# A change to a kernel

A Trainium2 kernel in Tile. Each change is traced through the code before it is run; then its result is given, and at the end why.

## The inputs

From the reference program:

~~~python
D_MODEL = 2048
BATCH = 1
SEQ = 256
DEPTH = 2
N_META = 16
ATTN_HEADS = 16
ATTN_HEAD_DIM = 64
ATTN_WIDTH = ATTN_HEADS * ATTN_HEAD_DIM
Q_BLOCK = 128
CONV_WIDTH = D_MODEL - ATTN_WIDTH
CONV_K = 3
PROJ_WIDTH = 3 * ATTN_WIDTH + ATTN_HEADS + 3 * CONV_WIDTH
S5_GROUP = 16
S5_GROUPS = D_MODEL // S5_GROUP
S5_STATE = 64
S5_MIN_DECAY = 1e-4
S5_DT_MIN = 1e-3
S5_DT_MAX = 1e-1
FFN_HIDDEN = int(math.ceil(8 * D_MODEL / 3 / 256) * 256)
NORM_EPS = 1e-6
N_EVEN = (DEPTH + 1) // 2
N_ODD = DEPTH // 2
kernel_name = "fox_shortconv_s5_hybrid_trunk"
_drawn_inputs = setup_inputs
def setup_inputs(seed: int = 0) -> dict:
    key = jax.random.key(seed)
    ks = jax.random.split(key, 24)
    f32 = jnp.float32
    D = D_MODEL
    def nrm(k, shape, scale):
        return jax.random.normal(k, shape, f32) * scale
    x = nrm(ks[0], (BATCH, SEQ, D), 1.0)
    meta_tokens = nrm(ks[1], (N_META, D), 1.0)
    norm_g = 1.0 + nrm(ks[2], (DEPTH, 4, D), 0.02)
    ab_w_in = nrm(ks[3], (N_EVEN, D, PROJ_WIDTH), D ** -0.5)
    ab_b_f = 3.0 + nrm(ks[4], (N_EVEN, ATTN_HEADS), 0.5)
    ab_conv_w = nrm(ks[5], (N_EVEN, CONV_K, CONV_WIDTH), CONV_K ** -0.5)
    ab_conv_b = nrm(ks[6], (N_EVEN, CONV_WIDTH), 0.02)
    ab_w_o = nrm(ks[7], (N_EVEN, D, D), D ** -0.5)
    s5_a_re = -0.5 + nrm(ks[8], (N_ODD, S5_GROUPS, S5_STATE), 0.01)
    s5_a_im = (jnp.pi * jnp.arange(S5_STATE, dtype=f32))[None, None, :] + nrm(ks[9], (N_ODD, S5_GROUPS, S5_STATE), 0.01)
    s5_log_step = jax.random.uniform(ks[10], (N_ODD, S5_GROUPS), f32, math.log(S5_DT_MIN), math.log(S5_DT_MAX))
    s5_b_re = nrm(ks[11], (N_ODD, S5_GROUPS, S5_STATE, S5_GROUP), (2 * S5_GROUP) ** -0.5)
    s5_b_im = nrm(ks[12], (N_ODD, S5_GROUPS, S5_STATE, S5_GROUP), (2 * S5_GROUP) ** -0.5)
    s5_c_re = nrm(ks[13], (N_ODD, S5_GROUPS, S5_GROUP, S5_STATE), (2 * S5_STATE) ** -0.5)
    s5_c_im = nrm(ks[14], (N_ODD, S5_GROUPS, S5_GROUP, S5_STATE), (2 * S5_STATE) ** -0.5)
    s5_d = nrm(ks[15], (N_ODD, D), 1.0)
    s5_w_glu1 = nrm(ks[16], (N_ODD, D, D), D ** -0.5)
    s5_w_glu2 = nrm(ks[17], (N_ODD, D, D), D ** -0.5)
    ffn_w_gate = nrm(ks[18], (DEPTH, D, FFN_HIDDEN), D ** -0.5)
    ffn_w_up = nrm(ks[19], (DEPTH, D, FFN_HIDDEN), D ** -0.5)
    ffn_w_down = nrm(ks[20], (DEPTH, FFN_HIDDEN, D), FFN_HIDDEN ** -0.5)
    return {"x": x, "meta_tokens": meta_tokens, "norm_g": norm_g,
            "ab_w_in": ab_w_in, "ab_b_f": ab_b_f, "ab_conv_w": ab_conv_w, "ab_conv_b": ab_conv_b, "ab_w_o": ab_w_o,
            "s5_a_re": s5_a_re, "s5_a_im": s5_a_im, "s5_log_step": s5_log_step,
            "s5_b_re": s5_b_re, "s5_b_im": s5_b_im, "s5_c_re": s5_c_re, "s5_c_im": s5_c_im,
            "s5_d": s5_d, "s5_w_glu1": s5_w_glu1, "s5_w_glu2": s5_w_glu2,
            "ffn_w_gate": ffn_w_gate, "ffn_w_up": ffn_w_up, "ffn_w_down": ffn_w_down}
def setup_inputs(seed=0):
    import zlib
    import numpy as np
    out = dict(_drawn_inputs(seed))
    spreads = {}
    factors = {'ab_conv_b': 3.06,
     's5_a_re': 200.0,
     's5_a_im': 38.712,
     's5_log_step': 41.824,
     's5_b_re': 53.968,
     's5_b_im': 53.928,
     's5_c_re': 53.544,
     's5_c_im': 53.76}
    for name, (base, spread) in spreads.items():
        noise = np.random.default_rng([zlib.crc32(name.encode()), seed]).standard_normal(out[name].shape)
        drawn = base * np.exp(spread * noise) if base else spread * noise
        out[name] = __import__('jax').numpy.asarray(drawn.astype(out[name].dtype))
    for name, factor in factors.items():
        out[name] = (out[name] * factor).astype(out[name].dtype)
    return out
~~~

## The kernel

This version passes the check below. Parts that the changes do not touch are left out, as marked.

~~~python
import math
from collections import deque
from contextlib import ExitStack
import concourse.bass as bass
import concourse.tile as tile
from concourse import mybir
from concourse.masks import make_identity
from concourse._compat import with_exitstack
F32 = mybir.dt.float32
F32R = mybir.dt.float32r
BF16 = mybir.dt.bfloat16
I32 = mybir.dt.int32
# ... lines 13 to 15 left out
PSUM = bass.MemoryType.PSUM
DRAM = bass.MemoryType.DRAM
P = 128
D = 2048
KT = D // P
NMETA = 16
NREAL = 256
NT = NMETA + NREAL
HEADS = 16
# ... lines 25 to 31 left out
PAIRS = 64
# ... lines 33 to 55 left out
class Weights:
    def __init__(self, nc, raws, parts):
        self.nc, self.raws, self.parts = nc, raws, parts
        self.plan = []
        self.raw, self.split = {}, {}
        self.nd = self.nh = self.nl = self.at = 0
        self.ahead = SA
    def add(self, src, shape):
        self.plan.append((src, shape))
# ... lines 65 to 76 left out
        t = self.raws.tile([P, CHUNK], F32, tag="raw", name=f"raw{i}")
# ... lines 78 to 83 left out
        self.raw[i] = t
# ... lines 85 to 89 left out
    def _lo(self, i):
        n = math.prod(self.plan[i][1])
        raw, hi = self.raw.pop(i), self.split[i][0]
        lo = self.parts.tile([P, CHUNK], F32R, tag="wlo", name=f"wlo{i}")
        self.nc.vector.tensor_tensor(lo[:, :n], raw[:, :n], hi[:, :n].bitcast(F32), op=ALU.subtract)
# ... lines 95 to 125 left out
):
    nc = tc.nc
    const = ctx.enter_context(tc.tile_pool(name="const", bufs=1))
    keep = ctx.enter_context(tc.tile_pool(name="keep", bufs=1))
    raws = ctx.enter_context(tc.tile_pool(name="raws", bufs=RB))
    parts = ctx.enter_context(tc.tile_pool(name="parts", bufs=WB))
    tmp = ctx.enter_context(tc.tile_pool(name="tmp", bufs=2))
    tiny = ctx.enter_context(tc.tile_pool(name="tiny", bufs=1))
    dram = ctx.enter_context(tc.tile_pool(name="dram", bufs=1, space=DRAM))
    ctx.enter_context(tc.manual_schedule())
    W = Weights(nc, raws, parts)
    def rows(w):
        return w.rearrange("(k p) c -> p k c", p=P)
    w_in = rows(ab_w_in[0])
    def three(base, j, k0):
        v = w_in[:, k0:k0 + 2, base:base + 3 * WIDTH].rearrange("p k (g c) -> p k g c", g=3)
        return v[:, :, :, j * P:(j + 1) * P]
    QKV, BCX = 0, 3 * WIDTH + HEADS
    for c in range(8):
        W.add(three(QKV, 0, 2 * c), (2, 3, P))
    W.add(w_in[:, :, 3 * WIDTH:BCX], (KT, HEADS))
    def tiles3(base, j):
        for g in range(3):
            c0 = base + g * WIDTH + j * P
            for k0 in (0, 8):
                W.add(w_in[:, k0:k0 + 8, c0:c0 + P], (8, P))
    IN_BLOCKS = [b for j in range(6) for b in ((BCX, j), (QKV, j + 1))] + [(QKV, 7), (BCX, 6), (BCX, 7)]
    for base, j in IN_BLOCKS:
        tiles3(base, j)
    def plan_cols(w, kts, c0, n, step=2):
        for k0 in range(kts[0], kts[1], step):
            k1 = min(k0 + step, kts[1])
            W.add(rows(w)[:, k0:k1, c0:c0 + n], (k1 - k0, n))
    for b in range(4):
        plan_cols(ab_w_o[0], (0, KT), b * 512, 512)
    def hidden_blocks(t0, t1):
        return [(a, min(a + 3, t1)) for a in range(t0, t1, 3)]
    def plan_ffn(l):
        for t0, t1 in THIRDS:
            for a, b in hidden_blocks(t0, t1):
                for k0 in range(0, KT, 2):
                    for w in (ffn_w_gate[l], ffn_w_up[l]):
                        W.add(rows(w)[:, k0:k0 + 2, a * P:b * P], (2, (b - a) * P))
            for o in range(4):
                plan_cols(ffn_w_down[l], (t0, t1), o * 512, 512)
    plan_ffn(0)
    GLU_ORDER = [(c, i) for c in range(6) for i in range(2)] + [(6, 0), (7, 0), (6, 1), (7, 1)]
    for a, b in GLU_BLOCKS:
        for c, i in GLU_ORDER:
            W.add(rows((s5_w_glu2, s5_w_glu1)[i][0])[:, 2 * c:2 * c + 2, a * P:b * P], (2, (b - a) * P))
    plan_ffn(1)
    ident = const.tile([P, P], F32, name="ident")
    make_identity(nc, ident)
    mean_w = const.tile([P, P], F32, name="mean_w")
    nc.vector.memset(mean_w, 1.0 / D)
    ones_w = const.tile([P, P], F32, name="ones_w")
    nc.vector.memset(ones_w, 1.0)
    ew = tiny.tile([P, 2], F32, name="ew")
    eps_t, warm_t = ew[:, 0:1], ew[:, 1:2]
    nc.vector.memset(eps_t, EPS)
    hT = keep.tile([P, KT, NT], F32, name="hT")
    xh = keep.tile([P, KT, NT], F32R, name="xh")
    xl = keep.tile([P, KT, NT], F32R, name="xl")
    m = keep.tile([P, KT, NT], F32, name="m")
    m_flat = m.rearrange("p k c -> p (k c)")
    mn = m_flat[:, :2 * D].rearrange("p (a d) -> p a d", a=2)
    act_scope = ExitStack()
    actp = act_scope.enter_context(tc.tile_pool(name="actp", bufs=1))
    ah = actp.tile([P, KT, NT], F32R, name="ah")
    al = actp.tile([P, KT, NT], F32R, name="al")
    a_scope = ExitStack()
    ap1 = a_scope.enter_context(tc.tile_pool(name="ap1", bufs=1))
    ap2 = a_scope.enter_context(tc.tile_pool(name="ap2", bufs=2))
    load_scope = ExitStack()
    ld = load_scope.enter_context(tc.tile_pool(name="ld", bufs=1))
    gn = ld.tile([P, P], F32, name="gn")
    cn = ld.tile([64, P], F32, name="cn")
    nc.scalar.dma_start(out=gn, in_=norm_g.rearrange("i j (k p) -> (i j k) p", p=P))
    def load_x(c0, c1):
        nc.sync.dma_start(out=mn[:, :, c0:c1], in_=x[0].rearrange("(a p) d -> p a d", p=P)[:, :, c0:c1])
    mt = ld.tile([NMETA, D], F32, name="mt")
    nc.sync.dma_start(out=mt, in_=meta_tokens)
    load_x(0, 128)
    nc.scalar.dma_start(out=cn[0:24, :], in_=ab_conv_w[0].rearrange("j (k p) -> (j k) p", p=P))
    nc.scalar.dma_start(out=cn[24:32, :], in_=ab_conv_b[0].rearrange("(k p) -> k p", p=P))
# ... lines 211 to 220 stand in the diff
    load_x(128, 512)
    W.dma(2)
    load_x(512, 1024)
    W.dma(3)
    load_x(1024, 1536)
    W.dma(4)
    load_x(1536, 2048)
    pt = aux()
    nc.tensor.transpose(pt[:, :P], gn, ident)
    nc.vector.tensor_copy(gT, pt[:, :P])
    pt = aux()
    nc.tensor.transpose(pt[:, :32], cn[:32, :], ident[:32, :32])
    nc.vector.tensor_copy(cT, pt[:, :32])
    def gcol(i, j, k):
        c = (i * 4 + j) * KT + k
        return gT[:, c:c + 1]
    def mm3(ps, hi, lo, bh, bl, first, last):
        nc.tensor.matmul(ps, hi, bh, start=first, stop=False)
        nc.tensor.matmul(ps, hi, bl, start=False, stop=False)
        nc.tensor.matmul(ps, lo, bh, start=False, stop=last)
    class Squares:
        def __init__(self, n, direct=2, cols=NT):
            self.n, self.i, self.direct, self.cols = n, 0, direct, cols
            self.acc, self.rest = None, []
        def add(self, src, eng=None):
            eng = eng or nc.gpsimd
            sq = tmp.tile([P, NT], F32, tag="sq", name="sq", bufs=6)
            nc.scalar.activation(sq[:, :self.cols], src, AF.Square)
            if self.i == 0:
                self.acc = tmp.tile([P, NT], F32, tag="sqacc", name="sqacc")
                eng.tensor_copy(self.acc[:, :self.cols], sq[:, :self.cols])
            elif self.i < self.n - self.direct:
                eng.tensor_tensor(self.acc[:, :self.cols], self.acc[:, :self.cols], sq[:, :self.cols], op=ALU.add)
            else:
                self.rest.append(sq)
            self.i += 1
        def root(self, ps):
            parts_ = self.rest[:1] + [self.acc] + self.rest[1:] if self.direct > 1 else [self.acc] + self.rest
            blocks = token_blocks(self.cols)
            nb = len(blocks)
            for i, t in enumerate(parts_):
                for b, (b0, b1, _) in enumerate(blocks):
                    nc.tensor.matmul(ps[:, b:b + 1], t[:, b0:b1], mean_w[:, :1], start=(i == 0 and b == 0),
                                     stop=(i == len(parts_) - 1), skip_group_check=True)
            v = self.v = tmp.tile([P, 4], F32, tag="rv", name="rv")
            nc.scalar.activation(v[:, :nb], ps[:, :nb], AF.Sqrt, bias=eps_t)
            nc.vector.reciprocal(v[:, :nb], v[:, :nb])
        def spread(self, po):
            for b, (b0, b1, k0) in enumerate(token_blocks(self.cols)):
                nc.tensor.matmul(po[:, b0 + k0:b1], self.v[:, b:b + 1].to_broadcast([P, P]), ident[:, k0:], start=True, stop=True)
            return po
        def rsqrt(self, new_bank, tag, in_psum=False):
            self.root(new_bank())
            po = self.spread(new_bank())
            if in_psum:
                return po
            r = tmp.tile([P, NT], F32, tag=tag, name=tag)
            nc.scalar.copy(r[:, :self.cols], po[:, :self.cols])
            return r
    def token_blocks(cols):
        return [(0, 128, 0), (128, 256, 0), (144, 272, 112)][:3 if cols == NT else 2]
    def block(outs, chunks, kt_of, x_h, x_l, total, done, tick):
        seen = 0
        for _ in range(chunks):
            hi, lo = W.next()
            nk = hi.shape[1]
            for o, ps in enumerate(outs):
                for k in range(nk):
                    kt = seen + k
                    cs = slice(o * P, (o + 1) * P)
                    mm3(ps, hi[:, k, cs], lo[:, k, cs], x_h[:, kt_of + kt], x_l[:, kt_of + kt], kt == 0, kt == total - 1)
                if seen + nk == total:
                    done(o)
            seen += nk
            tick()
    def block3(done):
        for o in range(3):
            ps = bank()[:, :NT]
            for k0 in (0, 8):
                hi, lo = W.next()
                for k in range(8):
                    mm3(ps, hi[:, k], lo[:, k], xh[:, k0 + k], xl[:, k0 + k], k0 + k == 0, k0 + k == KT - 1)
                if k0:
                    done(o, ps)
                tick()
    queues = [deque() for _ in range(3)]
    def tick():
        for q in queues:
            if q:
                for f in q.popleft():
                    f()
    def drain():
        while any(queues):
            tick()
# ... lines 315 to 322 stand in the diff
        nc.vector.tensor_copy(hT[:, k], pt[:, :NT])
        nc.scalar.activation(xh[:, k], hT[:, k], AF.Identity, scale=gcol(0, 0, k))
        ins.add(hT[:, k])
    def load_lo(k):
        nc.vector.scalar_tensor_tensor(xl[:, k], hT[:, k], gcol(0, 0, k), xh[:, k].bitcast(F32), op0=ALU.mult, op1=ALU.subtract)
    oh = ap1.tile([96, HEADS], BF16, name="oh")
    ident_b = const.tile([P, P], BF16, name="ident_b")
    mask_b = const.tile([P, P], BF16, name="mask_b")
    ones_r = ap1.tile([HEADS, NT], F32, name="ones_r")
    nc.vector.tensor_copy(ident_b, ident)
    nc.gpsimd.memset(mask_b, 0.0)
    nc.gpsimd.affine_select(out=mask_b, in_=mask_b, pattern=[[-1, P]], compare_op=ALU.is_ge, fill=NEG, base=0, channel_multiplier=1)
    nc.gpsimd.memset(ones_r, 1.0)
# ... lines 336 to 350 stand in the diff
        z = ap2.tile([HEADS, NT], F32, tag="fz", name="fz", bufs=1)
        a = ap2.tile([HEADS, NT], F32, tag="fa", name="fa", bufs=1)
        def f1():
            nc.vector.tensor_tensor(z, ps[:HEADS, :NT], r_in["r"][:HEADS], op=ALU.mult)
            nc.vector.tensor_scalar_add(z, z, bf_t)
            nc.vector.scalar_tensor_tensor(a, z, -1.0, z, op0=ALU.mult, op1=ALU.max)
            nc.scalar.activation(a, a, AF.Tanh, scale=0.5)
        def f2():
            nc.vector.tensor_scalar(a, a, 0.5, 0.5, op0=ALU.mult, op1=ALU.add)
            nc.scalar.activation(a, a, AF.Ln)
            warm(AF.Exp)
        def f3():
            nc.vector.scalar_tensor_tensor(z, z, 0.0, a, op0=ALU.min, op1=ALU.add)
# ... lines 364 to 374 stand in the diff
        st = {}
        pv = aux()
        for b, (b0, b1) in enumerate(QB):
            nc.tensor.transpose(pv[:b1 - b0, b * P:(b + 1) * P], v[:, b0:b1], ident)
        vn = ap2.tile([P, 2, P], F32, tag="vn", name="vn", bufs=1)
        for b, (b0, b1) in enumerate(QB):
# ... lines 381 to 407 stand in the diff
        for b, (b0, b1) in enumerate(QB):
            n = b1 - b0
            s = st["p"][b]
# ... lines 411 to 417 stand in the diff
                    nc.scalar.activation(pt[:n, h], sv[:, h], AF.Exp, bias=mx[:n, h:h + 1], accum_out=sm[:n, h:h + 1])
            else:
                n = 64
                pt = p2z
                nc.vector.tensor_reduce(mx[:n, :1], s[:n, :NT], axis=AX.X, op=ALU.max, negate=True)
                nc.scalar.activation(pt[:n], s[:n, :NT], AF.Exp, bias=mx[:n, :1], accum_out=sm[:n, :1])
            st["e"].append((n, pt, sm))
    def attn_norm(st, bs):
        for b in bs:
            n, pt, sm = st["e"][b]
            k = 2 if b < 2 else 1
            nc.vector.reciprocal(sm[:n, :k], sm[:n, :k])
            for h in range(k):
                v = pt[:n, h] if b < 2 else pt[:n]
                nc.vector.tensor_scalar_mul(v, v, sm[:n, h:h + 1])
    def attn_2(j, st):
        p0, p1 = st["e"][0][1], st["e"][1][1]
        px = aux()
        for b, (b0, b1) in enumerate(QB):
            nc.tensor.transpose(px[:b1 - b0, b * P:(b + 1) * P], p2z[:, b0:b1], ident)
        nc.scalar.copy(ptz[j % 2][:32], px[:32, 256:320])
        st["pt"] = []
        for h in range(2):
            f = slice(32 * h, 32 * h + 32)
            ps = aux()
            nc.tensor.transpose(ps[:, 0:128], p0[:, h], ident)
            nc.tensor.transpose(ps[:, 128:240], p1[:112, h, 0:128], ident[:112, :112])
            nc.tensor.transpose(ps[:112, 256:368], p1[:112, h, 128:240], ident[:112, :112])
            t = ap2.tile([P, 416], F32, tag="pt", name="pt")
            nc.scalar.copy(t[:, 0:240], ps[:, 0:240])
            nc.vector.tensor_copy(t[:, 240:272], px[:, f])
            nc.scalar.copy(t[:112, 272:384], ps[:112, 256:368])
            nc.vector.tensor_copy(t[:112, 384:416], px[:112, 128 + 32 * h:160 + 32 * h])
            st["pt"].append(t)
# ... lines 452 to 476 stand in the diff
    def bcx_done(j):
        st = {}
        def f(o, ps):
            r = r_in["r"]
            t = ap2.tile([P, NT], F32, tag="bcx"[o], name="bcx"[o], bufs=1 if o else 2)
            nc.vector.tensor_tensor(t, ps, r, op=ALU.mult)
            st[o] = t
            if o < 2:
                return
            z = ap2.tile([P, NT], F32, tag="z", name="z", bufs=1)
            acc = ap2.tile([P, NT], F32, tag="cv", name="cv", bufs=1)
            w = [cT[:, i * 8 + j:i * 8 + j + 1] for i in range(3)]
            nc.gpsimd.tensor_tensor(z, st[1], st[2], op=ALU.mult)
            jj = 8 + j
            def taps():
                nc.vector.scalar_tensor_tensor(acc[:, 1:], z[:, :NT - 1], w[1], acc[:, 1:], op0=ALU.mult, op1=ALU.add)
                nc.vector.scalar_tensor_tensor(acc[:, 2:], z[:, :NT - 2], w[0], acc[:, 2:], op0=ALU.mult, op1=ALU.add)
                nc.gpsimd.tensor_tensor(acc, acc, st[0], op=ALU.mult)
            queues[1].extend([
                [lambda: nc.scalar.activation(acc, z, AF.Identity, scale=w[2], bias=cT[:, 24 + j:25 + j])],
                [taps],
                [lambda: nc.scalar.copy(ah[:, jj], acc)],
                [lambda: nc.vector.tensor_tensor(al[:, jj], acc, ah[:, jj].bitcast(F32), op=ALU.subtract)],
            ])
        return f
    def bank():
        return psm.tile([P, 512], F32, tag="mm", name="mm")
    fg_ps = aux()
    qkv_ps = [bank() for _ in range(3)]
    st = {}
    cur = None
    warm(AF.Sqrt)
    for k in range(KT):
        if k == 0:
            load_kt(0)
            W.ahead = 1
            cur = W.next()
            W.ahead = SA
            load_kt(1)
            load_lo(0)
            load_kt(2)
            load_lo(1)
        elif k % 2 == 0:
            cur = W.next()
        if k + 3 < KT:
            load_kt(k + 3)
        if k + 2 < KT:
            load_lo(k + 2)
        for o in range(3):
            mm3(qkv_ps[o][:, :NT], cur[0][:, k % 2, o], cur[1][:, k % 2, o], xh[:, k], xl[:, k], k == 0, k == KT - 1)
    fg_hi, fg_lo = W.next()
    for k in range(KT):
        mm3(fg_ps[:HEADS, :NT], fg_hi[:, k], fg_lo[:, k], xh[:, k], xl[:, k], k == 0, k == KT - 1)
    ins.root(aux())
    load_scope.close()
    def qkv_first():
        r = r_in["r"] = tmp.tile([P, NT], F32, tag="r", name="r")
        nc.scalar.copy(r, ins.spread(aux())[:, :NT])
        warm(AF.Tanh)
        f = qkv_done(0, s0)
        for o in range(3):
            f(o, qkv_ps[o][:, :NT])
    s0 = st
    queues[0].extend([[qkv_first]] + fg_steps(fg_ps))
    def attend(j, s):
        queues[0].extend([
            [], [lambda: s.update(attn_1(j, s["q"], s["k"], s["v"]))], [lambda: attn_exp(s)], [lambda: attn_norm(s, (0,))],
            [lambda: attn_norm(s, (1, 2))], [lambda: attn_2(j, s)], [], [lambda: attn_3(j, s)]])
    attend(0, st)
    for base, j in IN_BLOCKS:
        if base == BCX:
            block3(bcx_done(j))
        else:
            st = {}
            block3(qkv_done(j, st))
            attend(j, st)
    pool = {}
    def open_m():
        sc = ExitStack()
        pool["m"] = sc.enter_context(tc.tile_pool(name="mp", bufs=1))
# ... lines 557 to 565 stand in the diff
                mt = m[:, 4 * b + o, :cols]
                if first and last and b == 3:
                    sqs.add(pss[o])
                    nc.vector.tensor_copy(mt, pss[o])
                    return
                if first:
                    nc.scalar.copy(mt, pss[o])
                else:
                    nc.vector.tensor_tensor(mt, mt, pss[o], op=ALU.add)
                if last:
# ... lines 576 to 582 stand in the diff
    m_scope = open_m()
    ps2_scope = ExitStack()
    psm = ps2_scope.enter_context(tc.tile_pool(name="psm2", bufs=8, space=PSUM))
    class Sandwich:
        def __init__(self, m, l, i, sqs, nxt, cols):
            self.m = m
            self.l, self.i, self.nxt, self.cols, self.at = l, i, nxt, cols, 0
            self.rs = sqs.rsqrt(bank, "rs", True)
            self.nsq = Squares(KT, direct=1, cols=cols)
        def step(self):
            cols, k = self.cols, self.at
            self.at += 1
            if k < KT:
                t = mt_([P, NT], "hn", 2)
                h = hT[:, k, NT - cols:]
                nc.vector.scalar_tensor_tensor(t[:, :cols], self.m[:, k, :cols], gcol(self.l, self.i, k), self.rs[:, :cols], op0=ALU.mult, op1=ALU.mult)
                (nc.gpsimd if k > 1 else nc.vector).tensor_tensor(h, h, t[:, :cols], op=ALU.add)
            if 0 <= k - 1 < KT:
                h = hT[:, k - 1, NT - cols:]
                nc.scalar.activation(xh[:, k - 1, :cols], h, AF.Identity, scale=gcol(*self.nxt, k - 1))
                self.nsq.add(h)
            for j in range(KT):
                if k == j + (1 if j < 2 else 2):
                    h = hT[:, j, NT - cols:]
                    nc.vector.scalar_tensor_tensor(xl[:, j, :cols], h, gcol(*self.nxt, j), xh[:, j, :cols].bitcast(F32), op0=ALU.mult, op1=ALU.subtract)
        def upto(self, n):
            while self.at < min(n, KT) + 2:
                self.step()
    def ffn(m, sw, cols, down=None):
        r = {}
        osq = Squares(KT, cols=cols)
        def scales():
            r["r"] = sw.nsq.rsqrt(bank, "r")
            warm(AF.Tanh)
            r["h"] = mt_([P, NT], "rh")
            nc.vector.tensor_scalar_mul(r["h"][:, :cols], r["r"][:, :cols], 0.5)
        for ti, (t0, t1) in enumerate(THIRDS):
            for a, b in hidden_blocks(t0, t1):
                n = b - a
                gps = [bank()[:, :cols] for _ in range(n)]
                ups = [bank()[:, :cols] for _ in range(n)]
                gs = mt_([P, 3, NT], "gs")
                us = mt_([P, 3, NT], "us")
                th = mt_([P, 3, NT], "th")
                for c in range(8):
                    for pss in (gps, ups):
                        sw.upto(2 * c + (UA if pss is gps else UB))
                        hi, lo = W.next()
                        if c == 7 and pss is gps and not r:
                            scales()
                        if c == 0:
                            for k in range(2):
                                for w, xx in ((hi, xh), (lo, xh), (hi, xl)):
                                    for o in range(n):
                                        nc.tensor.matmul(pss[o], w[:, k, o * P:(o + 1) * P], xx[:, k, :cols], start=(k == 0 and w is hi and xx is xh), stop=False)
                            tick()
                            continue
                        for o in range(n):
                            for k in range(2):
                                kt = 2 * c + k
                                mm3(pss[o], hi[:, k, o * P:(o + 1) * P], lo[:, k, o * P:(o + 1) * P],
                                    xh[:, kt, :cols], xl[:, kt, :cols], False, kt == KT - 1)
                            if c == 7 and pss is gps:
                                nc.vector.tensor_tensor(gs[:, o, :cols], pss[o], r["r"][:, :cols], op=ALU.mult)
                            elif c == 7:
                                nc.vector.tensor_tensor(us[:, o, :cols], pss[o], r["h"][:, :cols], op=ALU.mult)
                        if c == 7 and pss is gps:
                            nc.scalar.activation(th[:, :n, :cols], gs[:, :n, :cols], AF.Tanh, scale=0.5)
                        tick()
                ghv, uv, tv = gs[:, :n, :cols], us[:, :n, :cols], th[:, :n, :cols]
                dh, dl = ah[:, a - t0:b - t0, :cols], al[:, a - t0:b - t0, :cols]
                queues[2].extend([
                    [lambda ghv=ghv, tv=tv: nc.vector.scalar_tensor_tensor(ghv, tv, 1.0, ghv, op0=ALU.add, op1=ALU.mult)],
                    [lambda ghv=ghv, uv=uv: nc.vector.tensor_tensor(uv, uv, ghv, op=ALU.mult)], [lambda dh=dh, uv=uv: nc.scalar.copy(dh, uv)],
                    [lambda dh=dh, dl=dl, uv=uv: nc.vector.tensor_tensor(dl, uv, dh.bitcast(F32), op=ALU.subtract)]])
            if down:
                down(ti, t1 - t0)
            else:
                project(m, osq, t1 - t0, ah[:, :, :cols], al[:, :, :cols], 0, ti == 0, ti == 2, cols)
        return osq
    par_scope = ExitStack()
    pr = par_scope.enter_context(tc.tile_pool(name="pr", bufs=1))
# ... lines 665 to 669 left out
    sv = {n: pr.tile([P, PAIRS], F32, name=f"s_{n}") for n in sm_names}
    sv.update({n: const.tile([P, PAIRS], F32, name=f"s_{n}") for n in ("lbr", "lbi", "nlbi", "mag4")})
# ... lines 672 to 679 left out
    gk = sv["t0"].rearrange("p (q h) -> p q h", q=4)
# ... lines 681 to 687 left out
    def stt(o, a, sc, b, o0, o1):
        V.scalar_tensor_tensor(o, a, sc, b, op0=o0, op1=o1)
    M_, A_, S_ = ALU.mult, ALU.add, ALU.subtract
# ... lines 691 to 693 left out
    s = sv
# ... lines 695 to 714 left out
    def par_t():
        tt(s["dn"], s["dn"], s["gd"], M_)
        V.tensor_copy(s["an"][:, 2].rearrange("q (g p) -> q g p", g=2), s["ls"].unsqueeze(2).to_broadcast([PAIRS, 2, NST]))
        pt = bank()
        nc.tensor.transpose(pt[:32, 192:256], s["dn"], ident[:64, :64])
        V.tensor_copy(dT, pt[:32, 192:256])
        for i in range(3):
            nc.tensor.transpose(pt[:, i * 64:(i + 1) * 64], s["an"][:, i], ident[:64, :64])
        ts(s["lre"], pt[:, 0:64], -1e-4, 0.0, ALU.min, A_)
        V.tensor_copy(s["lim"], pt[:, 64:128])
        V.tensor_copy(s["dl"], pt[:, 128:192])
# ... lines 726 to 757 left out
    def e_angles():
        for n, tag in (("ph", "cw"), ("t", "bw"), ("n", "xb")):
            ev[n] = pr.tile([P, PAIRS, NE], F32, tag=tag, name=f"e_{n}")
        tt(ev["ph"], s["t3"].unsqueeze(2).to_broadcast([P, PAIRS, NE]), cidx.unsqueeze(1).to_broadcast([P, PAIRS, NE]), M_)
# ... lines 762 to 777 left out
    big.append(len(setup))
# ... lines 779 to 797 left out
    def cmul(o, v, ar, ai, t):
        arb = ar.unsqueeze(2).to_broadcast([P, 4, 16])
        aib = ai.unsqueeze(2).to_broadcast([P, 4, 16])
# ... lines 801 to 813 left out
    def par_tile(k):
        q = slice(4 * k, 4 * k + 4)
        d = loaded.setdefault(k, {})
        def load():
            for i, src in enumerate((s5_b_re, s5_b_im)):
# ... lines 819 to 825 left out
            for i, src in enumerate((s5_c_re, s5_c_im)):
                for g in range(2):
                    nc.sync.dma_start(out=d["cn"][:, i, g], in_=src[0, 8 * k:8 * k + 8].rearrange("g h p -> (g h) p"))
        def b_first():
            d["dd"] = pr.tile([32, 4, 32], F32, name="dd")
            G.tensor_tensor(d["dd"], ident[:32, :32].unsqueeze(1).to_broadcast([32, 4, 32]), dT[:, q].unsqueeze(2).to_broadcast([32, 4, 32]), op=M_)
            G.tensor_tensor(bx, bx, gk.unsqueeze(1).to_broadcast([P, 2, 4, 16]), op=M_)
            cmul([bc[:, i, :, T - 1] for i in range(2)], [bx[:, i] for i in range(2)], s["cre"][:, q], s["cim"][:, q], ct)
        def c_t():
            pt = d["pt"] = bank()
            for i in range(2):
                nc.tensor.transpose(pt[:, i * P:(i + 1) * P], d["cn"][:, i].rearrange("p g n -> p (g n)"), ident)
        def c_e():
            for i in range(2):
                for g in range(2):
                    r = slice(64 * g, 64 * g + 64)
                    v = d["pt"][r, i * P:(i + 1) * P].rearrange("p (q g h) -> p q g h", g=2, h=16)[:, :, g]
# ... lines 843 to 847 left out
        def b_wide(g):
            r, h = slice(64 * g, 64 * g + 64), slice(16 * g, 16 * g + 16)
            G.tensor_copy(wide["b"].rearrange("p i q n h -> p (i q n) h")[r, :, h], bc.rearrange("p i q n h -> p (i q n) h")[r])
        def c_wide(g):
            r, h = slice(64 * g, 64 * g + 64), slice(16 * g, 16 * g + 16)
            G.tensor_copy(wide["c"].rearrange("p i q n h -> p (i q) n h")[r, :, :, h], cc.rearrange("p i q n h -> p (i q) n h")[r, :, 1:])
        def xw(i):
            if not i:
                d["xw"] = pr.tile([P, 2, 512], F32, tag="xb", name="xw")
            pt = d["px"] = bank()
            for j in range(4):
                nc.tensor.transpose(pt[:, j * P:(j + 1) * P], wide["b"][:, i, j].rearrange("p s h -> p (s h)"), ident)
# ... lines 860 to 863 left out
        def kmat():
            pt = d["pk"] = bank()
            for j in range(4):
                for i in range(2):
                    nc.tensor.matmul(pt[:32, j * 64:(j + 1) * 64], wide["b"][:, i, j, T - 1], cc[:, i, j, :T].rearrange("p n h -> p (n h)"), start=(i == 0), stop=(i == 1))
        def k_first():
# ... lines 870 to 872 left out
            tt(o, v.unsqueeze(2).to_broadcast(sh), evn[:32].unsqueeze(1).unsqueeze(3).to_broadcast(sh), M_)
# ... lines 874 to 879 left out
        def etab(i):
# ... lines 881 to 887 left out
            lo = [es[:, x, :, :EB].unsqueeze(2).to_broadcast(sh) for x in range(2)]
            hi = [es[:, x, :, EB:].unsqueeze(3).to_broadcast(sh) for x in range(2)]
# ... lines 890 to 911 left out
    for i in range(0, big[0], 4):
        par.append(setup[i:min(i + 4, big[0])])
    for i in range(*big):
        par.append(setup[i:i + 1])
    for i in range(big[1], len(setup), 4):
        par.append(setup[i:i + 4])
    queues[1].extend(par)
    project(m, osq, KT, ah, al, 0, True, True, NT, range(1, 4))
    queues[1].extend([[]] * BL)
    queues[1].append([open_wide])
# ... lines 922 to 924 left out
    osq = ffn(m, Sandwich(m, 0, 1, osq, (0, 2), NT), NT)
    drain()
    osq.root(bank())
# ... lines 928 to 931 left out
    sg = ctx.enter_context(tc.tile_pool(name="sg", bufs=2))
    sp_scope = ExitStack()
    sp = sp_scope.enter_context(tc.tile_pool(name="sp", bufs=2))
    sps_scope = ExitStack()
    sps = sps_scope.enter_context(tc.tile_pool(name="sps", bufs=1, space=PSUM))
    spx_scope = ExitStack()
    spx = spx_scope.enter_context(tc.tile_pool(name="spx", bufs=3, space=PSUM))
# ... lines 939 to 954 left out
    def f_u(k):
        d = td[k]
        d["U"] = m_flat[:, 4 * NT * (k // 4):4 * NT * (k // 4 + 1)].rearrange("p (q k c) -> p q k c", q=4, k=4)[:, :, k % 4]
        tt(d["U"], d["U"], r_u.unsqueeze(1).to_broadcast([P, 4, NC]), M_)
# ... lines 959 to 965 left out
    def rot(d, src):
        c = d["w1"][:, :NT].unsqueeze(1).to_broadcast([P, 2, NT])
        n = d["w1"][:, NT:].unsqueeze(1).to_broadcast([P, 2, NT])
# ... lines 969 to 981 left out
    def f_scan(k):
# ... lines 983 to 990 left out
        lo, hi = slice(CM - 1, NC - 1), slice(CM, NC)
        G.tensor_tensor(xp[:, 0, :, hi], av[:, 0, :, lo], bv[:, 1, :, lo], op=S_)
        G.tensor_tensor(xp[:, 1, :, hi], av[:, 1, :, lo], bv[:, 0, :, lo], op=A_)
    def f_y(k):
        d = td[k]
        ps = sps.tile([P, 512], F32, tag="y", name="y")
        for j in range(4):
            o = ps[:NC - CM, j * P:(j + 1) * P]
# ... lines 999 to 1004 left out
        nc.scalar.copy(d["yn"].rearrange("c t q h -> c q t h"), ps[:NC - CM].rearrange("c (q t h) -> c q t h", q=4, t=T))
    def f_yt(k):
        d = td[k]
        pt = sps.tile([P, 512], F32, tag="yt", name="yt")
        n = NC - CM
        for t in range(T):
            nc.tensor.transpose(pt[:, t * n:(t + 1) * n], d["yn"][:, t].rearrange("c q h -> c (q h)"), ident[:n, :n])
        y = d["y"] = sp.tile([P, NREAL], F32, tag="yy", name="yy")
        nc.scalar.copy(y.rearrange("p (c t) -> p t c", t=T), pt[:, :NREAL].rearrange("p (t c) -> p t c", t=T))
# ... lines 1014 to 1033 left out
    rs = osq.spread(spx.tile([P, 2, 512], F32, tag="x", name="st1")[:, 0])
    sqs = {}
# ... lines 1036 to 1050 left out
    for k in range(KT + 2):
# ... lines 1052 to 1055 left out
        if 0 <= k - 1 < KT:
            sqs[k - 1] = tmp.tile([P, NT], F32, tag="sq", name="sq", bufs=6)
            nc.scalar.activation(sqs[k - 1], hT[:, k - 1], AF.Square)
# ... lines 1059 to 1063 left out
        if k - 2 in sqs:
            nc.tensor.matmul(xt[:, 0, :NT], mean_w, sqs.pop(k - 2), start=(k == 2), stop=(k == KT + 1))
        if k == KT + 1:
            r_u = tmp.tile([P, NT], F32, tag="r", name="r_u")[:, :NC]
            for t in range(T):
                p = slice(32 * t, 32 * t + 32)
# ... lines 1070 to 1090 left out
    psm = psg_scope.enter_context(tc.tile_pool(name="psg", bufs=6, space=PSUM))
    ps2_scope = ExitStack()
    mr = m[:, :, :NREAL]
    osq = Squares(KT, cols=NREAL)
    ths = {}
    for a, b in GLU_BLOCKS:
        n = b - a
        p2 = [bank()[:, :NREAL] for _ in range(n)]
        p1 = [bank()[:, :NREAL] for _ in range(n)]
# ... lines 1100 to 1102 left out
        def gate(o, a=a, p1=p1):
            tt(mr[:, a + o], p1[o], ths[a][:, o], M_)
            osq.add(mr[:, a + o])
# ... lines 1106 to 1125 left out
        if a == 0:
# ... lines 1127 to 1130 left out
            psm = ps2_scope.enter_context(tc.tile_pool(name="psm3", bufs=8, space=PSUM))
    act_scope = ExitStack()
    actp = act_scope.enter_context(tc.tile_pool(name="actp2", bufs=1))
    ah = actp.tile([P, 15, NREAL], F32R, name="ah2")
    al = actp.tile([P, 15, NREAL], F32R, name="al2")
# ... lines 1136 to 1140 left out
    def h_back(half, kq):
        pt = bank()
        for i in range(4):
            c0 = NMETA + half * P
            nc.tensor.transpose(pt[:, i * P:(i + 1) * P], hT[:, kq * 4 + i, c0:c0 + P], ident)
        queues[0].append([lambda: nc.scalar.copy(hn[:, half, kq * 512:(kq + 1) * 512], pt)])
    def last_down(ti, kts):
# ... lines 1148 to 1150 left out
        for cb in range(4):
            cs = slice(cb * 512, (cb + 1) * 512)
            pss = [bank() for _ in range(2)]
# ... lines 1154 to 1160 left out
            while seen < kts:
                group = [W.next() for _ in range(4 if end and seen + 8 >= kts else 1)]
                sizes = [hi.shape[1] for hi, _ in group]
                seen += sum(sizes)
                for a in range(2):
                    ts_ = slice(a * P, (a + 1) * P)
                    kt = seen - sum(sizes)
                    for (hi, lo), nk in zip(group, sizes):
                        for k in range(nk):
                            nc.tensor.matmul(pss[a], ah[:, kt, ts_], hi[:, k], start=(kt == 0), stop=False)
                            nc.tensor.matmul(pss[a], ah[:, kt, ts_], lo[:, k], start=False, stop=False)
                            nc.tensor.matmul(pss[a], al[:, kt, ts_], hi[:, k], start=False, stop=(kt == kts - 1))
                            kt += 1
                    if seen < kts:
                        continue
                    t = mn[:, a, cs]
                    if ti == 0:
                        nc.scalar.copy(t, pss[a])
                    elif end:
                        finish(a, t, pss[a])
                    else:
                        tt(t, t, pss[a], A_)
                        if ti == 2:
                            nc.scalar.activation(pss[a], t, AF.Square, accum_out=ss[:, a, cb:cb + 1])
                            tt(t, t, gb[:, cs], M_, G)
                tick()
    def finish(a, t, ps):
        r = rs[:, a:a + 1]
        for i in range(2):
            c = slice(256 * i, 256 * (i + 1))
            tt(t[:, c], t[:, c], ps[:, c], A_)
# ... lines 1192 to 1197 left out
        for cb in (1, 0, 2, 3):
            cs = slice(cb * 512, (cb + 1) * 512)
# ... lines 1200 to 1204 left out
        for cb in (0, 2, 1, 3):
            cs = slice(cb * 512, (cb + 1) * 512)
            nc.sync.dma_start(out=out[0, a * P:(a + 1) * P, cs], in_=mn[:, a, cs])
    ffn(mr, Sandwich(mr, 1, 1, osq, (1, 2), NREAL), NREAL, last_down)
# ... lines 1209 to 1215 left out
def kernel(**inputs):
# ... lines 1217 to 1223 left out
    for name in _INS:
        a = _np.ascontiguousarray(inputs[name])
        arrays[f"in_{name}_dram"] = a
        args.append(nc.dram_tensor(f"in_{name}_dram", a.shape, _mybir.dt.from_np(a.dtype), kind="ExternalInput").ap())
    for i, (shape, dtype) in enumerate(_OUTS):
        dt = _mybir.dt.from_np(_np.dtype(dtype))
        args.append(nc.dram_tensor(f"out_{i}_dram", shape, dt, kind="ExternalOutput").ap())
# ... lines 1231 to 1235 left out
~~~

## The check

Each version is built for the chip and then run in the instruction-level simulator with its race detector on. The run must end, and the outputs must be finite and agree with the reference within bounds. A version can fail by a data race, a semaphore race, a deadlock, NaN or inf, wrong values, a read of memory that it has not written, or a refusal by the build. The simulator fills memory that was never written with NaN and refuses most reads of bytes that still belong to an earlier tile. Tile gives a tile its slot at its first write; tiles of one tag take their slots in the order in which the code first writes them, while other ready work may be reordered; a deadlock over slots is found when the kernel is built.

## Change 1, to the kernel above

~~~diff
--- before.py
+++ after.py
@@ -211,10 +211,13 @@
     bf_t = tiny.tile([HEADS, 1], F32, name="bf_t")
     nc.scalar.dma_start(out=bf_t, in_=ab_b_f[0].rearrange("(h o) -> h o", o=1))
     ps_scope = ExitStack()
-    psm = ps_scope.enter_context(tc.tile_pool(name="psm", bufs=4, space=PSUM))
-    psa = ps_scope.enter_context(tc.tile_pool(name="psa", bufs=4, space=PSUM))
+    psm = ps_scope.enter_context(tc.tile_pool(name="psm", bufs=3, space=PSUM))
+    psa = ps_scope.enter_context(tc.tile_pool(name="psa", bufs=3, space=PSUM))
+    pss_ = ps_scope.enter_context(tc.tile_pool(name="pss", bufs=1, space=PSUM))
     def aux():
         return psa.tile([P, 512], F32, tag="aux", name="aux")
+    def heads():
+        return pss_.tile([P, 2, 512], F32, tag="sc", name="sc")
     gT = const.tile([P, P], F32, name="gT")
     cT = const.tile([P, 32], F32, name="cT")
     W.dma(1)
@@ -315,8 +318,11 @@
     def warm(func):
         nc.scalar.activation(warm_t, eps_t, func)
     ins = Squares(KT, direct=1)
+    lt = {}
     def load_kt(k):
-        pt = aux()
+        if k % 4 == 2:
+            lt[k] = heads()
+        pt = lt[k - k % 2][:, k % 2] if k % 4 > 1 else aux()
         f = slice(k * P, k * P + P)
         for t0, n, src in ((0, NMETA, mt[:, f]), (NMETA, P, mn[:, 0, f]), (NMETA + P, P, mn[:, 1, f])):
             nc.tensor.transpose(pt[:, t0:t0 + n], src, ident[:n, :n])
@@ -336,15 +342,12 @@
     nc.gpsimd.memset(oh, 0.0)
     for i in range(3):
         nc.vector.tensor_copy(oh[32 * i:32 * i + HEADS], ident_b[32 * i:32 * i + HEADS, 32 * i:32 * i + HEADS])
-    cpos = ap1.tile([96, NT], BF16, name="cpos")
     cneg = ap1.tile([96, NT], BF16, name="cneg")
-    nc.gpsimd.memset(cpos, 0.0)
     nc.gpsimd.memset(cneg, 0.0)
-    qz = [[ap1.tile([P, n], F32, name=f"qz{a}{h}") for h, n in enumerate((240, 240, 64))] for a in range(2)]
     vz = [ap1.tile([P, P], F32, name=f"vz{a}") for a in range(2)]
     p2z = ap1.tile([P, NT], F32, name="p2z")
     ptz = [ap1.tile([P, 64], F32, name=f"ptz{a}") for a in range(2)]
-    for t in [t for q in qz for t in q] + vz + [p2z] + ptz:
+    for t in vz + [p2z] + ptz:
         nc.gpsimd.memset(t, 0.0)
     r_in = {}
     def fg_steps(ps):
@@ -364,11 +367,10 @@
             nc.vector.tensor_tensor_scan(a, ones_r, z, 0.0, op0=ALU.mult, op1=ALU.add)
         def f4(i):
             s = slice(32 * i, 32 * i + HEADS)
-            nc.vector.tensor_copy(cpos[s], a)
+            nc.vector.tensor_scalar_mul(cneg[s], a, -1.0)
             if i < 2:
-                nc.vector.tensor_copy(z, cpos[s])
-                nc.vector.tensor_tensor(a, a, z, op=ALU.subtract)
-            nc.vector.tensor_scalar_mul(cneg[s], cpos[s], -1.0)
+                nc.vector.tensor_copy(z, cneg[s])
+                nc.vector.tensor_tensor(a, a, z, op=ALU.add)
         return [[f1], [f2], [f3], [lambda: f4(0)], [lambda: f4(1)], [lambda: f4(2)]]
     QB = [(0, 128), (128, 240), (240, 272)]
     def attn_1(j, q, k, v):
@@ -381,27 +383,22 @@
             dst = vn[:b1 - b0, b, :] if b < 2 else vz[j % 2][:32]
             nc.scalar.copy(dst, pv[:b1 - b0, b * P:(b + 1) * P])
         st["vn"] = vn
-        st["p"] = []
+        sc = heads()
+        st["p"] = [sc[:, :, 0:128], sc[:, :, 128:368], aux()]
         for b, (b0, b1) in enumerate(QB):
             n = b1 - b0
-            s = aux()
-            if b == 2:
-                nc.tensor.matmul(s[:64, :b1], q[2], k[:, :b1], start=True, stop=False, skip_group_check=True)
+            o, od = [], []
+            for h in range(2):
+                t = st["p"][b][:n, h] if b < 2 else st["p"][b][32 * h:32 * h + 32]
+                o.append(t[:, :b1])
+                od.append(t[:, b0:b1])
+            for h in range(2):
+                f = slice(64 * h, 64 * h + 64)
+                nc.tensor.matmul(o[h], q[f, b0:b1], k[f, :b1], start=True, stop=False, skip_group_check=True)
             for h in range(2):
                 hd = 2 * j + h
-                if b < 2:
-                    o = s[:n, h * 256:h * 256 + b1]
-                    od = s[:n, h * 256 + b0:h * 256 + b1]
-                else:
-                    o = s[32 * h:32 * h + 32, :b1]
-                    od = s[32 * h:32 * h + 32, b0:b1]
-                if b < 2:
-                    nc.tensor.matmul(o, q[h][:, b0:b1], k[:, :b1], start=True, stop=False)
-                g = b == 2
-                nc.tensor.matmul(o, oh[:, hd:hd + 1].to_broadcast([96, n]), cneg[:, :b1], start=False, stop=False, skip_group_check=g)
-                nc.tensor.matmul(o, cpos[:, b0:b1], oh[:, hd:hd + 1].to_broadcast([96, b1]), start=False, stop=False, skip_group_check=g)
-                nc.tensor.matmul(od, ident_b[:n, :n], mask_b[:n, :n], start=False, stop=True, skip_group_check=g)
-            st["p"].append(s)
+                nc.tensor.matmul(o[h], oh[:, hd:hd + 1].to_broadcast([96, n]), cneg[:, :b1], start=False, stop=False, skip_group_check=True)
+                nc.tensor.matmul(od[h], ident_b[:n, :n], mask_b[:n, :n], start=False, stop=True, skip_group_check=True)
         return st
     def attn_exp(st):
         st["e"] = []
@@ -411,7 +408,7 @@
             sm = ap2.tile([P, 2], F32, tag=f"sm{b}", name=f"sm{b}")
             mx = ap2.tile([P, 2], F32, tag=f"mx{b}", name=f"mx{b}")
             if b < 2:
-                sv = s[:n].rearrange("p (h k) -> p h k", h=2)[:, :, :b1]
+                sv = s[:n]
                 pt = ap2.tile([P, 2, b1], F32, tag=f"p{b}", name=f"p{b}", bufs=1)
                 nc.vector.tensor_reduce(mx[:n], sv, axis=AX.X, op=ALU.max, negate=True)
                 for h in range(2):
@@ -452,25 +449,25 @@
     def attn_3(j, st):
         ps = aux()
         vn = st["vn"]
-        for h in range(2):
-            f = slice(64 * h, 64 * h + 64)
-            t = st["pt"][h]
-            nc.tensor.matmul(ps[f, 0:272], vn[:, 0, f], t[:, 0:272], start=True, stop=False)
-            nc.tensor.matmul(ps[f, 128:272], vn[:112, 1, f], t[:112, 272:416], start=False, stop=False)
-            nc.tensor.matmul(ps[f, 240:272], vz[j % 2][:, f], ptz[j % 2][:, 32 * h:32 * h + 32], start=False, stop=True)
+        for b in range(3):
+            for h in range(2):
+                f = slice(64 * h, 64 * h + 64)
+                t = st["pt"][h]
+                if b == 0:
+                    nc.tensor.matmul(ps[f, 0:272], vn[:, 0, f], t[:, 0:272], start=True, stop=False)
+                elif b == 1:
+                    nc.tensor.matmul(ps[f, 128:272], vn[:112, 1, f], t[:112, 272:416], start=False, stop=False)
+                else:
+                    nc.tensor.matmul(ps[f, 240:272], vz[j % 2][:, f], ptz[j % 2][:, 32 * h:32 * h + 32], start=False, stop=True)
         nc.scalar.copy(ah[:, j], ps[:, :NT])
         queues[0].append([lambda: nc.vector.tensor_tensor(al[:, j], ps[:, :NT], ah[:, j].bitcast(F32), op=ALU.subtract)])
     def qkv_done(j, st):
         def f(o, ps):
             r = r_in["r"]
+            t = ap2.tile([P, NT], F32, tag="qkv"[o], name="qkv"[o])
             if o == 0:
-                t = qz[j % 2]
-                for h in range(2):
-                    f = slice(64 * h, 64 * h + 64)
-                    nc.vector.scalar_tensor_tensor(t[h][f], ps[f, :240], 0.125, r[f, :240], op0=ALU.mult, op1=ALU.mult)
-                    nc.vector.scalar_tensor_tensor(t[2][f, 32 * h:32 * h + 32], ps[f, 240:], 0.125, r[f, 240:], op0=ALU.mult, op1=ALU.mult)
+                nc.vector.scalar_tensor_tensor(t, ps, 0.125, r, op0=ALU.mult, op1=ALU.mult)
             else:
-                t = ap2.tile([P, NT], F32, tag="qkv"[o], name="qkv"[o])
                 nc.vector.tensor_tensor(t, ps, r, op=ALU.mult)
             st["qkv"[o]] = t
         return f
@@ -557,9 +554,9 @@
         return sc
     def mt_(shape, tag, bufs=1):
         return pool["m"].tile(shape, F32, tag=tag, name=tag, bufs=bufs)
-    def project(m, sqs, kts, x_h, x_l, kt0, first, last, cols, blocks=range(4)):
+    def project(m, sqs, kts, x_h, x_l, kt0, first, last, cols, blocks=range(4), extra=()):
         for b in blocks:
-            pss = [bank()[:, :cols] for _ in range(4)]
+            pss = [(aux() if b < len(extra) and o == 3 else bank())[:, :cols] for o in range(4)]
             if last and b == 3:
                 warm(AF.Sqrt)
             def done(o, b=b, pss=pss):
@@ -576,7 +573,7 @@
                     sqs.add(mt)
             block(pss, (kts + 1) // 2, kt0, x_h, x_l, kts, done, tick)
     osq = Squares(KT)
-    project(m, osq, KT, ah, al, 0, True, True, NT, (0,))
+    project(m, osq, KT, ah, al, 0, True, True, NT, (0,), (0,))
     drain()
     a_scope.close()
     ps_scope.close()
~~~

### Trace

1. The hunks, in order.
   - Pools: `psm` 4→3, `psa` 4→3, new `pss` with one `[P, 2, 512]` F32 tile, tag `sc`, through `heads()`.
   - `load_kt`: k%4 in {2,3} transposes into halves of a `heads()` tile held in `lt`; other k use `aux()`.
   - Constants: `cpos` and `qz` and their memsets go.
   - `f4`: `cneg` is formed straight from `a`; the residual becomes `a + z`.
   - `attn_1`: scores of blocks 0 and 1 go into `sc`, block 2 into `aux()`; q·k contracts 64 rows per head; the `cpos` matmul goes.
   - `attn_exp`: `sv = s[:n]`.
   - `attn_3`: loop order b outside h.
   - `qkv_done`: q becomes an `ap2` tile, tag `q`.
   - `project`: `extra` draws the fourth output from `aux()` for the first call.

2. PSUM space. A `sc` tile is 2·512·4 = 4096 bytes, two banks. 3 + 3 + 2 = 8 banks, which is the whole PSUM. SBUF: `ap1` loses 2·(240+240+64)·4 = 4352 bytes and 544 of `cpos`; `ap2` gains 2·1088 = 2176. It shrinks.

3. `load_kt`. k=0,1: `aux()`. k=2: `lt[2]`, half 0; k=3: `lt[3-1]`, half 1. k=4,5: `aux()`. k=6: a new `sc` tile in the single slot, whose earlier readers (`tensor_copy(hT[:, k], ...)` for 2 and 3) are emitted earlier. k=14,15 end the same way, before any `attn_1`. Each half is one bank, written over 0:272 by the three transposes and read over `:NT`. Closed.

4. `f4`. i=0: `cneg[0:16]` = bf16(-a), z = that value, a + z = a − bf16(a): the former residual. i=1 repeats at partition 32; i=2 stores the last part at 64. The three parts sum to −a through `oh`, whose ones sit in rows 32i+hd. The other rows of `cneg` are zeroed by the memset that stays.

5. Does dropping `cpos` alter the result? It added c[q], constant along a score row. `attn_exp` subtracts the row maximum and `attn_norm` divides by the row sum, so the constant cancels. The diagonal mask still applies through `ident_b` and `mask_b`.

6. `attn_1` shapes. b=0: `sc[:, h, 0:128]`, b1=128. b=1: `sc[:, h, 128:368]` on 112 rows, 240 columns, `od` columns 128:240 of it. b=2: `aux()` partitions 32h..32h+32, 272 columns, `od` 240:272. Operands q[f] and k[f] start at the same partition, 0 or 64, as a row tile needs. `attn_exp` reads exactly these columns, and for b=2 partitions 0:64.

7. Do accumulation groups clear each other? Heads of blocks 0 and 1 lie in different banks. Block 1's `start=True` clears block 0's bits in that bank, but block 0's last matmul (`od`, stop) precedes it and nothing adds there later. For b=2 both heads share a bank on quadrants 0 and 1; the Trainium skill's PSUM page makes the cleared zone bank times written quadrants, so head 1's start leaves head 0's bits set. In `attn_3`, f is 0:64 and 64:128, quadrants {0,1} and {2,3}: interleaving the heads is equally separate.

8. Can the row tiles collide? Consecutive q·k matmuls use rows 0-63 and 64-127. For b<2 their banks differ. For b=2 the bank is shared but on quadrants 0 and 1. The TensorE tiling guide quoted in the Trainium skill's PSUM page says different row tiles must not access one bank at once; the measured error it reports is for one bank times quadrant, and the column tiles here differ. A residual risk, small.

9. q tile. `t` in tag `q` is fully written from `ps` over 272 columns and read by `attn_1`. Two buffers, with the same lifetime as k: q(0) is read at tick 9, q(2) is written near tick 20. Closed.

10. `aux` slots, now three. `fg_ps` is held from its first matmul until `f1` at tick 2; `root` and `spread` take the other two. In `attn_2`, `px` plus two `ps` make three. Worst case: `attn_3(0)` at tick 15 appends its `al` step behind `attend(1)`, so its bank is held until tick 24. At tick 21 two slots remain: `px` takes one, and the h=1 `ps` waits on copies of the h=0 `ps` emitted earlier. At tick 23 `attn_3(1)` finds a free slot. The last attention steps end by tick 90, before `project`, so `extra` meets no long holder. `extra=(0,)` gives b=0, o=3 an `aux` bank, so four outputs fit; the later call uses `psm2`.

11. `psm` slots, now three. `qkv_ps` holds all three until `qkv_first` reads them. `block3` writes its first `bank()` with eight k of matmuls before the first `tick()`, which emits `qkv_first`. Formerly the fourth slot served here. Does this close a cycle? The first block3 matmul needs `qkv_ps[0]` released; the release needs `f(0, ...)`, which needs `r`, which needs the `spread` matmul, later in the code on the same engine. Strict program order on TensorE would deadlock. The stated allocation rule keeps order only among tiles of one tag and lets other ready work move ahead. `spread` writes tag `aux`, has a free slot (step 10), and reads only `v` from `ins.root` and `ident`; neither depends on the waiting matmul. The weight splits it needs nothing from. So under that rule `spread`, the copy and the three reads go first and the slots free up. `tc.manual_schedule()` could restrict this; its effect is not printed, so the point stays open on that side.

12. Subsequent `block3` calls use one bank per o and read it in `done`, emitted at once; three slots suffice.

13. Weighing. Numerics, shapes, bits and aux lifetimes hold. The riskiest new access is the first `block3` bank with `psm` at three slots; it closes because `nc.tensor.matmul(po[:, b0 + k0:b1], ...)` in `spread` is ready work in another tag. Should the manual schedule hold TensorE to code order, a slot deadlock at build would be the first failure. The forecast leans to a pass.

Verdict before the run: it passes the check (chance of passing: 60 in 100).

### Result

The version deadlocked.

~~~text
DeadlockException: Deadlock detected!
Tile mm_607 (needed by I-614, InstMatmult from kernel.py::241) is waiting for a slot of tag 'mm' (without tag= or offset=, a tile's tag is its name) of pool 'psm' (bufs=3); all of that tag's slots are held by mm_176, mm_177, mm_178.
Tile raw15_655 (needed by I-656, InstDMACopy from kernel.py::83) is waiting for a slot of tag 'raw' of pool 'raws' (bufs=4); all of that tag's slots are held by raw11_487, raw12_520, raw13_544, raw14_612.
If the tiles on a line above must be live at the same time, raise bufs= for their tag or give some of them another tag.
  line 1228, in kernel: with _tile.TileContext(nc) as tc:
~~~

## Trying a fix

Step 11 names this cycle and wrongly lets `spread` overtake: mm_607 is the first `block3` bank, and mm_176, mm_177, mm_178 are `qkv_ps`. Line raw15_655 likely follows from the stalled weight stream. A repair must emit `qkv_first` before that matmul; a fourth `psm` bank would exceed PSUM.

~~~diff
--- before.py
+++ after.py
@@ -541,4 +541,5 @@
             [lambda: attn_norm(s, (1, 2))], [lambda: attn_2(j, s)], [], [lambda: attn_3(j, s)]])
     attend(0, st)
+    tick()
     for base, j in IN_BLOCKS:
         if base == BCX:
~~~

The added `tick()` pops `[qkv_first]`, so `spread` and the three reads of `qkv_ps` precede the first `block3` matmul and free all of `mm`. `fg_ps`, root and spread fit the three `aux` slots. The remaining steps shift by one tick against the blocks, with their mutual order kept. The remaining risk is one the deadlock hid: `attn_3` now opens both heads' groups in one bank without `skip_group_check`, though on separate quadrants. A pass is likely. Chance of passing: 80 in 100.

The patched version passed the check.

The run confirms that with `qkv_first` emitted ahead of the first `block3` matmul the check passes, the `attn_3` order included; the patched version was not run on a chip. The patch cures the fault for the check and keeps the whole change. The try's "must" is too strong: from the code, drawing only the first `block3` bank from `heads()`, whose slot is free at that point, would also let TensorE reach `spread`. That version was not run. The patch gives up an overlap: the 24 matmuls that stood between `ins.root` and `spread` can no longer fill the wait for the square root and reciprocal.

## Why change 1 failed

The deciding rule is that TensorE work kept its written order. Its likely source is `ctx.enter_context(tc.manual_schedule())`, and the deadlock agrees with it: a matmul that waits for a slot holds back later matmuls on its engine, ready ones of another tag included.

Before the change the fourth `psm` slot took the new bank, so TensorE could go on past it to `spread`.

On a chip. The build stops while the instructions are being ordered, so no program exists and nothing reaches a chip.

The trace in hindsight. Step 11 found the whole cycle and then closed it wrongly: "So under that rule `spread`, the copy and the three reads go first and the slots free up." It set the general allowance for reordering above `ctx.enter_context(tc.manual_schedule())`, which the step itself named as the doubt. Step 13 repeats the false closing, "it closes because `nc.tensor.matmul(po[:, b0 + k0:b1], ...)` in `spread` is ready work in another tag", and ranks the pass above that doubt.

Steps 2 and 10 hold on the points that the repair rests on: the eight banks leave no room for a fourth `psm` slot, and `spread` finds a free `aux` slot. Step 12 is right about later blocks. Step 8 left a small doubt over block 2's two heads in one bank; the patched version keeps those lines and passed the check with them.

To carry over. When a pool loses slots in a kernel under `tc.manual_schedule()`, count the tiles still held when the next tile of that tag is first written. If they fill the tag, check that the release of the slot it needs does not depend, directly or through another engine's queue, on the waiting instruction or on work written later on its engine.
